# A change to a kernel

A Trainium2 kernel in raw Bass. Each change is traced through the code before it is run; then its result is given, and at the end why.

## The inputs

From the reference program:

~~~python
D_MODEL = 1024
BATCH = 1
SEQ = 512
DEPTH = 1
D_MIX = D_MODEL
GLA_WIDTH = D_MIX // 2
GLA_HEADS = 4
GLA_DV = GLA_WIDTH // GLA_HEADS
GLA_DK = GLA_DV // 2
GLA_KW = GLA_HEADS * GLA_DK
GLA_GATE_RANK = 16
GLA_TAU = 16.0
GLA_CHUNK = 64
ATT_WIDTH = D_MIX - GLA_WIDTH
ATT_HEADS = 8
ATT_HD = ATT_WIDTH // ATT_HEADS
ROT_DIM = ATT_HD // 4
ROPE_THETA = 500000.0
DILATED_PATTERNS = ((128, 1), (512, 4), (2048, 16))
ATT_BLOCK = 128
D_FF = 2816
EPS = 1e-6
IN_SIZES = (GLA_KW, GLA_KW, GLA_WIDTH, GLA_WIDTH, GLA_GATE_RANK, ATT_WIDTH, ATT_WIDTH, ATT_WIDTH)
D_IN = GLA_KW * 2 + GLA_WIDTH * 2 + GLA_GATE_RANK + ATT_WIDTH * 3
kernel_name = "hymba_gla_dilated_macaron_layer"
_drawn_inputs = setup_inputs
def setup_inputs(seed: int = 0) -> dict:
    key = jax.random.key(seed)
    ks = jax.random.split(key, 20)
    f32 = jnp.float32
    def nrm(k, shape, fan_in):
        return jax.random.normal(k, shape, f32) * (fan_in ** -0.5)
    def gain(k, shape):
        return 1.0 + 0.02 * jax.random.normal(k, shape, f32)
    x = jax.random.normal(ks[0], (BATCH, SEQ, D_MODEL), f32)
    positions = jnp.broadcast_to(jnp.arange(SEQ, dtype=jnp.int32)[None, :], (BATCH, SEQ))
    return {
        "x": x,
        "positions": positions,
        "ffn1_norm": gain(ks[1], (DEPTH, D_MODEL)),
        "ffn1_w1": nrm(ks[2], (DEPTH, D_MODEL, D_FF), D_MODEL),
        "ffn1_w3": nrm(ks[3], (DEPTH, D_MODEL, D_FF), D_MODEL),
        "ffn1_w2": nrm(ks[4], (DEPTH, D_FF, D_MODEL), D_FF),
        "mix_norm": gain(ks[5], (DEPTH, D_MODEL)),
        "w_in": nrm(ks[6], (DEPTH, D_MODEL, D_IN), D_MODEL),
        "gla_w_a2": nrm(ks[7], (DEPTH, GLA_GATE_RANK, GLA_KW), GLA_GATE_RANK),
        "gla_b_a": 0.01 * jax.random.normal(ks[8], (DEPTH, GLA_KW), f32),
        "gla_out_norm": gain(ks[9], (DEPTH, GLA_WIDTH)),
        "att_out_norm": gain(ks[10], (DEPTH, ATT_WIDTH)),
        "w_out": nrm(ks[11], (DEPTH, D_MIX, D_MODEL), D_MIX),
        "ffn2_norm": gain(ks[12], (DEPTH, D_MODEL)),
        "ffn2_w1": nrm(ks[13], (DEPTH, D_MODEL, D_FF), D_MODEL),
        "ffn2_w3": nrm(ks[14], (DEPTH, D_MODEL, D_FF), D_MODEL),
        "ffn2_w2": nrm(ks[15], (DEPTH, D_FF, D_MODEL), D_FF),
        "final_norm": gain(ks[16], (D_MODEL,)),
    }
def setup_inputs(seed=0):
    import zlib
    import numpy as np
    out = dict(_drawn_inputs(seed))
    spreads = {}
    factors = {'ffn1_norm': 4.655,
     'gla_b_a': 25.91,
     'gla_out_norm': 156.916,
     'att_out_norm': 87.273,
     'ffn2_norm': 25.359,
     'final_norm': 23.348}
    for name, (base, spread) in spreads.items():
        noise = np.random.default_rng([zlib.crc32(name.encode()), seed]).standard_normal(out[name].shape)
        drawn = base * np.exp(spread * noise) if base else spread * noise
        out[name] = __import__('jax').numpy.asarray(drawn.astype(out[name].dtype))
    for name, factor in factors.items():
        out[name] = (out[name] * factor).astype(out[name].dtype)
    return out
~~~

## The kernel

This version passes the check below. Parts that the changes do not touch are left out, as marked.

~~~python
import math
from contextlib import ExitStack
import numpy as np
import concourse.bass as bass
from concourse import mybir
F32 = mybir.dt.float32
F32R = mybir.dt.float32r
I32 = mybir.dt.int32
U32 = mybir.dt.uint32
ALU = mybir.AluOpType
ACT = mybir.ActivationFunctionType
P = 128
D = 1024
S = 512
KC = D // P
ST = S // P
# ... lines 17 to 19 left out
GLA_W, GLA_H, GLA_DV, GLA_DK, GLA_KW, GLA_RANK, CHUNK = 512, 4, 128, 64, 256, 16, 64
ATT_W, ATT_H, HD, ROT = 512, 8, 64, 16
# ... lines 22 to 26 left out
T_GQ, T_GK, T_GR, T_AQ, T_AK, T_GA = 0, 2, 4, 8, 9, 16
UP_W, A_W, V_W = 2 * D, 2 * D, 4 * S
# ... lines 29 to 31 left out
GA_COLS = 32
MIX_TILES = 1 + 16 + 8 + 8
BANK_CREDIT = 4
# ... lines 35 to 40 left out
PAIRS = KC // 2
# ... lines 42 to 44 left out
G_FFN1, G_MIX, G_FFN2, G_FINAL, G_GLA, G_ATT, G_BA = 0, 8, 16, 24, 32, 36, 40
N_GAINS = 42
# ... lines 47 to 51 left out
PER_PAIR = len(ATT_TILES)
ATT_STEPS = PER_PAIR * ATT_H // 2
HALF = S // 2
PROB_BUFS = 3
MOVES = 16
# ... lines 57 to 64 stand in the diff
MAGIC = 1.5 * 2.0 ** 23
TWO_PI = (6.28125, 0.00193500518798828125, 2 * math.pi - 6.28125 - 0.00193500518798828125)
SCORE_SCALE = HD ** -0.5
FAR = -1e30
def layer_program(nc, xw_dram, positions, gains_in, up1, down1, w_proj, w_ga, w_v, w_a2, w_o, up2, down2,
                  const_in, masks_in, final_gain, out):
    ctx = ExitStack()
    with ctx:
        def sb(name, shape, dt=F32, scope=ctx):
            return scope.enter_context(nc.sbuf_tensor(name, shape, dt))
        def sem(name):
            return ctx.enter_context(nc.semaphore(name))
# ... lines 77 to 88 left out
        projT = sb("projT", [P, 17, S], F32, mix_low)
# ... lines 90 to 95 left out
        cat_lo = sb("cat_lo", [P, GLA_H, S], F32R, cat_low)
        sb("over_cat_lo", [P, 17 - T_GR - GLA_H, S], F32, cat_low)
        cat_hi = sb("cat_hi", [P, GLA_H, S], F32R, cat_low)
# ... lines 99 to 107 left out
        w_hi = [sb(f"w_hi{j}", [P, UP_W], F32R) for j in range(2)]
        w_lo = [sb(f"w_lo{j}", [P, UP_W], F32R) for j in range(2)]
# ... lines 110 to 115 left out
        gains = sb("gains", [P, N_GAINS, 1])
        credit = sb("credit", [P, 1])
        wa2 = sb("wa2", [P, GLA_KW])
        rstd = sb("rstd", [P, S])
# ... lines 120 to 162 left out
        att_g = [sb(f"att_g{g}", [P, S], F32, late) for g in range(GLA_H)]
# ... lines 164 to 166 left out
        wa2_lo = sb("wa2_lo", [P, GLA_KW], F32R, late)
        late.close()
        late = ExitStack()
        spread_halves = [sb(f"spread{j}", [P, S], F32R, late)[:] for j in range(2)]
# ... lines 171 to 177 stand in the diff
        spare_chunk = PARTS[0][1] - 1
        att_sum_halves = h_hi[:, 5, :], h_lo[:, 5, :]
        sum_halves = [(hidden_mem[n][0][:, spare_chunk, :], hidden_mem[n][1][:, spare_chunk, :]) for n in (1, 1, 2)]
        ps = [ctx.enter_context(nc.psum_tensor(f"bank{b}", [P, S], F32)) for b in range(8)]
# ... lines 182 to 205 left out
        w_split = sem("w_split")
# ... lines 207 to 220 left out
        tile_out = sem("tile_out")
        v_half = sem("v_half")
        h_free = sem("h_free")
# ... lines 224 to 257 left out
        pt_out = sem("pt_out")
# ... lines 259 to 266 left out
        k_moved = sem("k_moved")
        dve_scaled = sem("dve_scaled")
        act_scaled = sem("act_scaled")
        cat_round = sem("cat_round")
# ... lines 271 to 284 stand in the diff
        gla_rstd = sem("gla_rstd")
        gla_spread_done = sem("gla_spread_done")
        og_rows = sem("og_rows")
        gla_half = sem("gla_half")
# ... lines 289 to 313 left out
        U_LAST = 2 * FFN_UNITS + MIX_UNITS - KC
# ... lines 315 to 321 left out
        def slot_of(u):
            return first_half[u] % 2
        def split_count(u):
            return first_half[u] + (u in sevens) + 1
# ... lines 326 to 331 left out
        def spare(lo, hi, step=1):
            return x[:, lo:hi:step, S:S + 2 * P]
# ... lines 334 to 343 left out
                u0, t0 = u0 + KC, t0 + KC
            return out
        def hidden(phase):
# ... lines 347 to 352 stand in the diff
            return x[:, lo // (2 * P):hi // (2 * P), S:S + 2 * P]
        def quarters(tokens):
            return tokens.rearrange("p (a f) -> p a f", f=2 * P)
# ... lines 356 to 380 left out
        def _(sp):
            def load(u, i, src):
                if not (isinstance(i, int) and u + 2 * i < 2):
                    sp.wait_ge(w_split, split_count(u - 2) if isinstance(i, int) else first_half[u] - 1 + 2 * i)
# ... lines 385 to 412 left out
            sp.wait_ge(tile_out, BANK_CREDIT + FFN_TILES - KC)
# ... lines 414 to 431 left out
        def _(pool):
# ... lines 433 to 443 left out
            for table, quarter in ((rope_s, 0.0), (rope_c, 0.25)):
# ... lines 445 to 454 left out
                last = nc.gpsimd.tensor_scalar(table[:], table[:], 3.1415925, -3.1415925, ALU.min, ALU.max)
# ... lines 456 to 462 left out
        def _(act):
# ... lines 464 to 480 left out
            def round_half(m):
                u, side = halves[m]
                if u in sevens:
                    round_raw(u, side)
                    round_sums(u, side)
                else:
                    split(u, 0, unit_size(u))
            def split_next(u, i, tiles):
                if isinstance(i, int):
                    u, i = u + 2 * i, 0
                    if split_count(u) + 1 < len(halves):
                        act.wait_ge(tile_done, tiles)
                        round_half(split_count(u) + 1)
                else:
                    act.wait_ge(tile_done, tiles)
                    split(u + 2, i, unit_size(u + 2))
            def round_h(layer, m, col):
                nc.scalar.activation(h_hi[:, m, :], x[:, m, 0:S], ACT.Copy,
                                     scale=gains[:, col + m, :]).then_inc(h_round, 1)
            def square_x(layer, m):
                act.wait_ge(sq_added, 9 * (layer - 1) + 1 + m)
                act.nop(nofuse=True)
                nc.scalar.activation(square[:], x[:, m, 0:S], ACT.Square).then_inc(sq_done, 1)
# ... lines 504 to 670 left out
            U, T = U_MIX - 1, T_MIX
# ... lines 672 to 709 left out
            def move_tile(n, w):
                t = T + 17 + 2 * n + w
                act.wait_ge(tile_done, t + 1)
                act.wait_ge(tile_out, BANK_CREDIT + t)
                nc.scalar.activation(projT[:, T_AQ + 2 * n + w, :], ps[w][:], ACT.Copy).then_inc(tile_out, 1)
# ... lines 715 to 722 left out
            nc.scalar.activation(sq_gla[0], ps[4][:], ACT.Ln, bias=const[:, C_EPS:C_EPS + 1],
                                 scale=1.0 / GLA_DV).then_inc(gla_ln, 1)
            act.wait_ge(gla_ln, 1)
            nc.scalar.activation(sq_gla[0], sq_gla[0], ACT.Exp, scale=-0.5).then_inc(gla_rstd, 1)
            act.wait_ge(gla_rstd, 1)
            nc.scalar.activation(spread_halves[0], sq_gla[0], ACT.Copy).then_inc(spread_round, 1)
            def exp_scores(s):
                for e in range(2):
                    act.wait_ge(s_masked, 2 * s + e + 1)
                    for i, cols in strips(s):
                        q = stat(s, i, e)
                        strip = probs[s % PROB_BUFS][e][:, cols]
                        ins = nc.scalar.activation(strip, strip, ACT.Exp, bias=negm[:, q:q + 1], scale=-1.0,
                                                   accum_out=den[:, q:q + 1])
                    ins.then_inc(exp_done, 1)
            def round_quarter(u, q, tiles):
# ... lines 739 to 742 left out
                nc.scalar.activation(w_hi[slot_of(u)][:, cols], raw[u % 2][:, cols],
                                     ACT.Copy).then_inc(quarter_round if q < 3 else w_round, 1)
            def scale_scalar(s):
                act.wait_ge(rden_done, s + 1)
                for e in range(2):
                    if on_scalar(s, e):
                        for i, cols in strips(s):
                            q = stat(s, i, e)
                            strip = probs[s % PROB_BUFS][e][:, cols]
                            ins = nc.scalar.activation(strip, strip, ACT.Copy, scale=rden[:, q:q + 1])
                        ins.then_inc(act_scaled, 1)
            def move_probsT(s):
                width = strip_width(s)
                for e in range(2):
# ... lines 757 to 760 left out
                    nc.scalar.activation(probsT[s % 2][e][:, 0:width], ps[2 + e][:, 0:width], ACT.Copy).then_inc(pt_out, 1)
            def high_concat(g):
                act.wait_ge(gla_half, g + 1)
                nc.scalar.activation(cat_hi[:, g, :], o_gla[g][:], ACT.Copy).then_inc(cat_round, 1)
# ... lines 765 to 772 stand in the diff
                if k in TILE_STEPS:
                    tile = 2 + TILE_STEPS.index(k)
                    move_tile(tile // 2, tile % 2)
                if k == 8:
                    scale_scalar(k - 1)
                    move_probsT(k - 2)
                if k < ATT_STEPS:
                    exp_scores(k)
                if 1 <= k <= ATT_STEPS and k != 8 and on_scalar(k - 1, 1):
# ... lines 782 to 784 left out
                if k in (1, 4):
                    n = (1, 4).index(k) + 1
                    split_next(U + 9 + n, 0, T + 19 + 2 * n)
                if 7 <= k < 11:
                    round_quarter(U + 14, k - 7, T + 25)
                if 1 <= k <= GLA_H:
                    high_concat(k - 1)
                if k in (7, 10, 12):
                    high_heads((7, 10, 12).index(k))
            nc.scalar.activation(credit[:], ones[:, 0:1], ACT.Ln)
# ... lines 795 to 812 stand in the diff
            act.wait_ge(h_free, 1)
            round_h(2, 6, G_FFN2)
            act.wait_ge(tile_out, BANK_CREDIT + TO + 8)
            round_h(2, 7, G_FFN2)
            square_x(2, 7)
# ... lines 818 to 825 left out
            for t in range(ST):
# ... lines 827 to 835 left out
                nc.scalar.activation(nrm[:, 1, t:t + 1], tok_sq[:, 2 * t + 1:2 * t + 2], ACT.Sqrt,
                                     bias=tok_ms[:, t:t + 1], scale=1.0 / D).then_inc(tok_root, 1)
            act.wait_ge(tok_rstd, ST)
            act.wait_ge(tok_weighed, 1)
            for q in range(2):
                cols = slice(q * HALF, q * HALF + HALF)
                nc.scalar.activation(x_tok[:, ST - 1, cols], ffn_mem[2][3][:, cols], ACT.Copy,
                                     scale=nrm[:, 1, ST - 1:ST]).then_inc(fin_last, 1)
# ... lines 844 to 848 left out
        def _(dve):
            def split(u, i, size):
                dve.wait_ge(w_round, first_half[u] + 1 + 2 * i)
                nc.vector.tensor_tensor(w_lo[slot_of(u)][:, 0:size], raw[u % 2][:, 0:size],
                                        w_hi[slot_of(u)][:, 0:size].bitcast(F32), ALU.subtract).then_inc(w_split, 1)
            def quads(cols):
                return cols.rearrange("p (a f) -> p a f", f=2 * P)
            def add_blocks(u):
# ... lines 857 to 859 left out
                if s:
                    dve.wait_ge(w_split, first_half[sevens[s - 1]] + 2)
                a22, a21 = quads(r[:, B22_AT:B22_AT + QUAD]), quads(r[:, B21_AT:B21_AT + QUAD])
                a11, a12 = quads(r[:, B11_AT:B11_AT + QUAD]), quads(r[:, B12_AT:B12_AT + QUAD])
                nc.vector.tensor_tensor(spare(0, 2), a22, a21, ALU.add).then_inc(w_sums, 1)
                nc.vector.tensor_tensor(spare(4, 6), a11, a21, ALU.add).then_inc(w_sums, 1)
                dve.wait_ge(w_sums, 4 * s + 2)
                nc.vector.tensor_tensor(spare(2, 4), spare(0, 2), a11, ALU.add).then_inc(w_sums, 1)
                dve.wait_ge(w_sums, 4 * s + 3)
                nc.vector.tensor_tensor(spare(6, 8), spare(2, 4), a12, ALU.add).then_inc(w_sums, 1)
            def low_half(m):
# ... lines 871 to 874 left out
                s, hi, lo = sevens.index(u), w_hi[m % 2], w_lo[m % 2]
# ... lines 876 to 892 left out
            def split_next(u, i):
                if isinstance(i, int):
                    m = split_count(u + 2 * i) + 1
                    if m < len(halves):
                        split_half(m)
                else:
                    split(u + 2, i, unit_size(u + 2))
# ... lines 900 to 909 left out
            def low_squares(n):
                dve.wait_ge(sq_round, n + 1)
                high, low = sum_halves[n]
# ... lines 913 to 1100 left out
            U, T = U_MIX - 1, T_MIX
# ... lines 1102 to 1105 left out
            for p in range(2):
                dve.wait_ge(z_done, p + 1)
                nc.vector.tensor_tensor(gt[0][p][:], ps[5 - p][:], rstd[:], ALU.mult).then_inc(z_scaled, 1)
# ... lines 1109 to 1119 left out
            def rotate(n):
                t = T_AQ + n
                dve.wait_ge(tile_out, BANK_CREDIT + T + 17 + n + 1)
# ... lines 1123 to 1132 left out
            def rotated(n):
# ... lines 1134 to 1136 left out
                nc.vector.tensor_tensor(projT[:, t, :], projT[:, t, :], (square, sumsq)[n % 2][:],
                                        ALU.add).then_inc(rope_done, 1)
            def mask_scores(s):
                for e in range(2):
# ... lines 1141 to 1143 left out
                    for i, cols in strips(s):
                        q = stat(s, i, e)
                        ins = nc.vector.tensor_tensor_reduce(
# ... lines 1147 to 1149 left out
                    ins.then_inc(s_masked, 1)
            def split_quarter(u, q):
# ... lines 1152 to 1156 left out
                ins = nc.vector.tensor_tensor(w_lo[slot_of(u)][:, cols], raw[u % 2][:, cols],
                                              w_hi[slot_of(u)][:, cols].bitcast(F32), ALU.subtract)
                if q == 3:
                    ins.then_inc(w_split, 1)
            def scale_probs(s):
# ... lines 1162 to 1166 left out
                for e in range(2):
                    if not on_scalar(s, e):
                        for i, cols in strips(s):
                            q = stat(s, i, e)
# ... lines 1171 to 1181 stand in the diff
                    dve.wait_ge(att_summed, p - 1)
                nc.vector.tensor_tensor(sq_att[0], sq_att[0], sq_att[p], ALU.add).then_inc(att_summed, 1)
            def low_att_squares():
                dve.wait_ge(att_sq_round, 1)
                high, low = att_sum_halves
                nc.vector.tensor_tensor(low, sq_att[0], high.bitcast(F32), ALU.subtract).then_inc(att_sq_split, 1)
            def gla_cumsum(p):
                dve.wait_ge(log_done, p + 1)
                chain(nc.vector.scalar_tensor_tensor(gt[0][p][:], gt[0][p][:], 0.0, gt[1][p][:], ALU.min, ALU.subtract))
                nc.vector.tensor_tensor_scan(gt[1][p][:], masks[:, M_SCAN:M_SCAN + S], gt[0][p][:], 0.0,
                                             ALU.mult, ALU.add).then_inc(b_done, 1)
            def gla_decay(p):
# ... lines 1194 to 1197 left out
                nc.vector.tensor_tensor(square[:].rearrange("p (c t) -> p c t", t=CHUNK),
                                        b[:, :, CHUNK - 1:CHUNK].broadcast_to([P, NCH, CHUNK]), b,
                                        ALU.subtract).then_inc(tail_done, 1)
            def gla_scale(p):
                dve.wait_ge(et_done, p + 1)
                nc.vector.tensor_tensor(gt[1][p][:], projT[:, T_GK + p, :], gt[1][p][:], ALU.mult).then_inc(gla_ready, 1)
# ... lines 1204 to 1207 left out
            def gla_scores_out(g, bank):
                dve.wait_ge(ag_done, g + 1)
                nc.vector.copy_predicated(att_g[g][:], masks[:, M_TRI:M_TRI + S].bitcast(U32),
                                          ps[bank][:]).then_inc(ag_out, 1)
            def gla_states():
                dve.wait_ge(u_done, 2 * (NCH - 1))
                for c in range(NCH - 1):
                    for p in range(2):
                        u = ps[4 + 2 * p + c % 2][:, (c // 2) * P:(c // 2 + 1) * P]
                        if c == 0:
                            ins = nc.vector.tensor_copy(state[p][:, 1, :], u)
                        else:
                            dve.wait_ge(state_done, 2 * c + p - 1)
                            ins = nc.vector.scalar_tensor_tensor(
                                state[p][:, c + 1, :], state[p][:, c, :],
                                gt[0][p][:, c * CHUNK + CHUNK - 1:c * CHUNK + CHUNK], u, ALU.mult, ALU.add)
                        ins.then_inc(state_done, 1)
            def gate_gains():
                dve.wait_ge(gr_done, 4)
                for g in range(GLA_H):
                    tile = projT[:, T_GR + g, :]
                    nc.vector.tensor_scalar(tile, tile, gains[:, G_GLA + g, :], None, ALU.mult).then_inc(gr_gained, 1)
            def gla_gated_output(g):
                dve.wait_ge(gr_gained, g + 1)
                dve.wait_ge(og_squared, g + 1)
                nc.vector.tensor_tensor(o_gla[g][:], ps[4 + g][:], projT[:, T_GR + g, :], ALU.mult).then_inc(og_gated, 1)
            def low_spread():
                dve.wait_ge(spread_round, 1)
                high, low = spread_halves
                nc.vector.tensor_tensor(low, sq_gla[0], high.bitcast(F32), ALU.subtract).then_inc(spread_split, 1)
# ... lines 1238 to 1242 left out
            def low_concat(g, low, tile, high):
                dve.wait_ge(gla_half, g + 1)
                dve.wait_ge(cat_round, g + 1)
                nc.vector.tensor_tensor(low, tile, high.bitcast(F32), ALU.subtract).then_inc(cat_ready, 1)
# ... lines 1247 to 1319 left out
            nc.vector.tensor_tensor(rope_c[:], rope_c[:], rstd[:], ALU.mult).then_inc(rope_scaled, 1)
# ... lines 1321 to 1338 left out
            for t in range(ST):
                dve.wait_ge(tile_done, T + 13 + t + 1)
# ... lines 1341 to 1357 left out
            for k in range(ATT_STEPS + 1):
# ... lines 1359 to 1361 left out
                if k < ATT_STEPS:
# ... lines 1363 to 1367 left out
                if rotates:
                    rotate(2 + TILE_STEPS.index(k))
                if rotates and k < 5:
                    rotated(2 + TILE_STEPS.index(k))
                if 2 <= k < 2 + GLA_H:
                    g = k - 2
                    low_concat(g, cat_lo[:, g, :], o_gla[g][:], cat_hi[:, g, :])
                if k in (1, 4):
# ... lines 1376 to 1416 stand in the diff
                    add_square(2, m - 1)
            dve.wait_ge(tile_out, BANK_CREDIT + TO + KC)
            low_h(16 + KC - 1, KC - 1, G_FFN2)
# ... lines 1420 to 1430 left out
        def _(pe):
            def product(out, a_hi, a_lo, b_hi, b_lo, first, last):
                nc.tensor.matmul(out, a_hi, b_hi, start=first, stop=False)
                nc.tensor.matmul(out, a_hi, b_lo, start=False, stop=False)
                return nc.tensor.matmul(out, a_lo, b_hi, start=False, stop=last)
            def tile_of(slot, w, bank, order=range(KC), wait=None, base=0, hidden_g=None, col_of=proj_col):
                m_hi, m_lo = hidden_g or (h_hi, h_lo)
                for pos, k in enumerate(order):
                    if wait is not None:
                        pe.wait_ge(wait, base + pos + 1)
                    col = col_of(w, k) if hidden_g is None else k * P
                    last = product(ps[bank][:], w_hi[slot][:, col:col + P], w_lo[slot][:, col:col + P],
                                   m_hi[:, k, :], m_lo[:, k, :], pos == 0, pos == len(order) - 1)
                last.then_inc(tile_done, 1)
            def channel_sums(n, bank):
                pe.wait_ge(ones_rounded, 1)
                pe.wait_ge(sq_split, n + 1)
                high, low = sum_halves[n]
                nc.tensor.matmul(ps[bank][:], ones_r[:], high, start=True, stop=False)
                nc.tensor.matmul(ps[bank][:], ones_r[:], low, start=False, stop=True).then_inc(sums_done, 1)
            def ffn(layer, base, tbase, g_hi, g_lo, gate, prod):
                gb, sums = FT * (layer // 2), tok_sums[1 + layer // 2]
                for kind, u0, t0, n, a in ffn_phases(base, tbase):
                    if in_tokens(layer, kind, a):
                        continue
                    def eight(f):
                        first = layer and a == 0 and f == 0
                        pe.wait_ge(w_split, split_count(u0 + f))
                        for w in range(2):
                            t = t0 + 2 * f + w
                            if not u0 + f == 2:
                                pe.wait_ge(tile_out, t + BANK_CREDIT - 3)
                            tile_of(slot_of(u0 + f), w, 2 * (f % 2) + w, wait=h_ready if first and w == 0 else None,
                                    base=8 * layer, col_of=up_col)
                            if first and w == 1:
                                pe.wait_ge(sq_added, 9 * layer)
                                pe.wait_ge(tile_out, BANK_CREDIT + t0)
                                channel_sums(NORM[layer], 6)
                    def seven(f):
# ... lines 1470 to 1472 left out
                        def term(out, side, at, tokens, start=False):
                            hi, lo = w_hi[(m + side) % 2], w_lo[(m + side) % 2]
                            for p in range(PAIRS):
# ... lines 1476 to 1480 left out
                                last = nc.tensor.matmul(out, lo[:, cols], both[:, 0, :], start=False, stop=p == PAIRS - 1,
# ... lines 1482 to 1503 left out
                    def first_unit():
# ... lines 1505 to 1509 left out
                        for k in range(KC):
                            weights_ready(k, first_round, w_round)
                            pe.wait_ge(h_round, k + 1)
                            for w in range(2):
                                col = (2 * k + w) * P
# ... lines 1515 to 1654 left out
            def project_heads(n, w, half, chunks=None):
# ... lines 1656 to 1659 left out
                slot = slot_of(U + 9 + n)
                for c in chunks:
                    col = (w * KC + c) * P
                    last = product(ps[w][:], w_hi[slot][:, col:col + P], w_lo[slot][:, col:col + P],
# ... lines 1664 to 1686 left out
            def gla_sums():
                pe.wait_ge(og_squared, GLA_H)
                pe.wait_ge(og_gated, 1)
                for g in range(GLA_H):
                    last = nc.tensor.matmul(ps[4][32 * g:32 * g + 32, :], ones[:, 0:32], sq_gla[g], start=True, stop=True)
                last.then_inc(gla_sums_done, 1)
            def gla_spread():
                pe.wait_ge(spread_split, 1)
                pe.wait_ge(og_gated, GLA_H)
                for low in range(2):
                    for g in range(GLA_H):
                        row = slice(32 * g, 32 * g + 1)
                        ins = nc.tensor.matmul(ps[4 + g][:], ones_r[row, :], spread_halves[low][row, :],
                                               start=not low, stop=bool(low), skip_group_check=True)
                        if low:
                            ins.then_inc(gla_spread_done, 1)
            pe.wait_ge(ag_out, GLA_H)
# ... lines 1704 to 1721 left out
            def scores(s):
# ... lines 1723 to 1729 left out
                for i, cols in strips(s):
                    pieces = 2 if i else 1
                    width = P * (i + 1) // pieces
                    for c in range(pieces):
                        for e in range(2):
                            r = HD * e
                            last = nc.tensor.matmul(ps[4 + e][:, cols.start + c * width:cols.start + (c + 1) * width],
                                                    projT[r:r + HD, T_AQ + 2 * p, i * P:(i + 1) * P],
                                                    projT[r:r + HD, T_AK + 2 * p, c * width:(c + 1) * width],
                                                    start=True, stop=True)
                            if i == strips(s)[-1][0] and c == pieces - 1:
                                last.then_inc(s_done, 1)
            def transpose_probs(s):
                for e in range(2):
                    q = 2 * s + e
                    pe.wait_ge(act_scaled if on_scalar(s, e) else dve_scaled, scaled_count(s, e))
                    if s:
                        pe.wait_ge(pt_out, q - 1)
                    else:
                        pe.wait_ge(tile_out, BANK_CREDIT + T + 17)
                    for j in range(strip_width(s) // P):
                        last = nc.tensor.transpose(ps[2 + e][:, j * P:(j + 1) * P],
                                                   probs[s % PROB_BUFS][e][:, j * P:(j + 1) * P], ident)
                    last.then_inc(pt_done, 1)
            def weigh_values(s):
# ... lines 1755 to 1761 stand in the diff
                pe.wait_ge(pt_out, 2 * s + 2)
                for i, cols in strips(s):
                    for j in range(i + 1):
                        for e in range(2):
                            h, at = 2 * p + e, cols.start + j * P
                            last = nc.tensor.matmul(ps[6 + p % 2][HD * e:HD * (e + 1), i * P:(i + 1) * P],
                                                    att_values(j, h), probsT[s % 2][e][:, at:at + P],
# ... lines 1769 to 1804 stand in the diff
                    scores(k)
                for h in range(len(HEAD_STEPS)):
                    if HEAD_STEPS[h] == k:
                        project_heads((h + 2) // 4 + 1, (h + 2) % 4 // 2, (h + 2) % 2)
                for h in range(len(PART_STEPS)):
                    if PART_STEPS[h] == k:
                        gla_part(h // 2, h % 2)
                if 2 <= k < ATT_STEPS + 2:
# ... lines 1813 to 1836 stand in the diff
                tok, slot, col = slice(t * P, (t + 1) * P), slot_of(U_LAST + k // 2), k % 2 * D + half * S
                return product(last_bank(t, half)[:], g_hi[:, k, tok], g_lo[:, k, tok], w_hi[slot][:, col:col + S],
                               w_lo[slot][:, col:col + S], k == 0, k == LAST_KC - 1)
            pe.wait_ge(tile_out, BANK_CREDIT + T_LAST - 2 * LAST_KC)
            for k in range(LAST_KC - STAIR):
                if k % 2 == 0:
                    pe.wait_ge(w_split, split_count(U_LAST + k // 2))
                pe.wait_ge(g_ready, FT + PARTS[1][0] + k + 1)
                for t in range(ST):
                    if k == 0 and t >= 2:
                        pe.wait_ge(tile_out, BANK_CREDIT + T_LAST - 2 * (3 - t))
                    for half in range(2):
                        ins = last_product(t, half, k)
                if k % 2:
                    ins.then_inc(unit_done, 1)
            pe.wait_ge(w_split, split_count(U_LAST + LAST_UNITS - 2))
# ... lines 1853 to 1857 left out
            pe.wait_ge(w_split, split_count(U_LAST + LAST_UNITS - 1))
            for t in range(ST):
                for half in range(2):
                    for k in range(LAST_KC - (2 if t < 2 else 4), LAST_KC):
                        ins = last_product(t, half, k)
                    ins.then_inc(tile_done, 1)
def _constants():
# ... lines 1865 to 1879 left out
    c[:, C_SGN] = np.where(dim < ROT // 2, -1.0, np.where(dim < ROT, 1.0, 0.0))
    return c, masks
def _blocks(w, width=P):
    k, n = w.shape
    return w.reshape(k // P, P, n // width, width).transpose(2, 1, 0, 3).reshape(n // width, P, k // P * width)
def kernel(x, positions, ffn1_norm, ffn1_w1, ffn1_w3, ffn1_w2, mix_norm, w_in, gla_w_a2, gla_b_a, gla_out_norm,
           att_out_norm, w_out, ffn2_norm, ffn2_w1, ffn2_w3, ffn2_w2, final_norm):
    import concourse.bacc as bacc
    from concourse.bass_utils import run_bass_kernel_spmd
    def col(v):
        return np.asarray(v).reshape(-1, P).T
    def ffn(w1, w3, w2):
        gates, ups = (_blocks(np.asarray(v)[0]).reshape(FT, P, PAIRS, 2, P) for v in (w1, w3))
        up = np.concatenate([ups[:, :, :, 1], ups[:, :, :, 0], gates[:, :, :, 0], gates[:, :, :, 1]], axis=2)
        up = up.reshape(FT, P, UP_W)
        w2 = np.asarray(w2)[0]
        return up, [_blocks(w2[a * P:b * P]) for a, b in PARTS]
# ... lines 1897 to 1902 stand in the diff
    up1, (d1a, d1b) = ffn(ffn1_w1, ffn1_w3, ffn1_w2)
    first = np.stack([_blocks(np.asarray(v)[0])[0].reshape(P, KC, P) for v in (ffn1_w1, ffn1_w3)])
    first = first.transpose(2, 1, 0, 3).reshape(KC, P, 2 * P)
    up2, (d2a, _) = ffn(ffn2_w1, ffn2_w3, ffn2_w2)
    d2b = np.asarray(ffn2_w2)[0][PARTS[1][0] * P:].reshape(LAST_UNITS, 2, P, D).transpose(0, 2, 1, 3)
    d2b = d2b.reshape(LAST_UNITS, P, 2 * D)
    arrays = {
        "xw": np.concatenate([np.asarray(x)[0].T.reshape(KC, P, S), first], axis=2),
        "positions": np.asarray(positions).reshape(1, S),
        "gains": np.concatenate([col(v) for v in (ffn1_norm, mix_norm, ffn2_norm, final_norm, gla_out_norm,
                                                  att_out_norm, gla_b_a)], axis=1),
        "up1": up1, "down1a": d1a, "down1b": d1b,
        "w_proj": pairs(np.concatenate([_blocks(w[:, c:c + n]) for c, n in
                                        [(GQ, GLA_KW), (GK, GLA_KW), (GR, GLA_W)] +
                                        [(c + P * n, P) for n in range(4) for c in (AQ, AK)]])),
# ... lines 1918 to 1924 stand in the diff
    }
    arrays = {k: np.ascontiguousarray(v) for k, v in arrays.items()}
    nc = bacc.Bacc("TRN2", target_bir_lowering=False, num_devices=1)
    ap = {k: nc.dram_tensor("in_" + k, v.shape, mybir.dt.from_np(v.dtype), kind="ExternalInput").ap() for k, v in arrays.items()}
    out = nc.dram_tensor("out", (ST, P, D), F32, kind="ExternalOutput").ap()
    layer_program(nc, ap["xw"], ap["positions"], ap["gains"], ap["up1"], (ap["down1a"], ap["down1b"]), ap["w_proj"],
                  ap["w_ga"], ap["w_v"], ap["w_a2"], ap["w_o"], ap["up2"], (ap["down2a"], ap["down2b"]),
                  ap["const"], ap["masks"], ap["final_gain"], out)
    r = run_bass_kernel_spmd(nc, [{"in_" + k: v for k, v in arrays.items()}], core_ids=[0])
    return r.results[0]["out"].reshape(1, S, D)
~~~

## The check

Each version is built for the chip and then run in the instruction-level simulator with its race detector on. The run must end, and the outputs must be finite and agree with the reference within bounds. A version can fail by a data race, a semaphore race, a deadlock, NaN or inf, wrong values, a read of memory that it has not written, or a refusal by the build. The simulator fills memory that was never written with NaN and refuses most reads of bytes that still belong to an earlier tile. The race detector takes semaphore waits and drains, with what follows from them, as order. Queue order serves between TensorE's matmuls and transposes, except in the row-tile case below; on another engine it does not order a compute instruction's write after an earlier compute instruction's read, whatever the distance. It also counts as data races, when nothing orders them, two engines on one PSUM bank and 32-partition quadrant, reads included; two matmuls from different row tiles of one tiling mode into one bank and quadrant; and two Pool instructions in which different Q7 cores both read or both write the same 16 partitions, the cores being counted from each operand's start partition. A wait on an engine's compute instruction covers its earlier compute instructions. Most reads of SBUF or PSUM bytes last written under another tensor's name are refused, padding included.

## Change 1, to the kernel above

~~~diff
--- before.py
+++ after.py
@@ -57,8 +57,8 @@
 MOVES_BEFORE = {2: range(0, 5), 3: range(5, 11), 4: range(11, MOVES)}
 SHARED_FROM = 8
 NORM = {0: 0, 2: 2}
-GLA_BANKS = (0, 1, 4, 5)
-ATT_BANKS = (6, 2, 3, 7)
+OUT_BANKS = (0, 1, 4, 5, 2, 3, 6, 7)
+OUT_GROUP = 4
 TILE_STEPS = (0, 1, 2, 4, 5, 7)
 HEAD_STEPS = (0, 0, 1, 1, 2, 3, 4, 4, 5, 6)
 PART_STEPS = (7, 8, 10, 11, 12, 13, 13, 14)
@@ -171,7 +171,6 @@
         late.close()
         mix.close()
         sq_att = [projT[:, T_GQ + p, :] for p in range(4)]
-        out_part = [projT[:, T_AQ + j, :] for j in range(2)]
         o_gla = [gt[1][0], gt[1][1], gt[2][0], gt[2][1]]
         sq_gla = [projT[:, T_GK, :], projT[:, T_GK + 1, :], gt[0][0][:], gt[0][1][:]]
         ffn_mem[2], (x_tok, tok_sq, tok_ms, x_blocks) = ffn_memory(2)
@@ -271,14 +270,14 @@
         cat_ready = sem("cat_ready")
         att_round = sem("att_round")
         att_ready = sem("att_ready")
+        att_raw = sem("att_raw")
+        att_scaled = sem("att_scaled")
         att_squared = sem("att_squared")
         att_summed = sem("att_summed")
         att_sums_done = sem("att_sums_done")
         att_ln = sem("att_ln")
         att_rstd = sem("att_rstd")
         gla_part_done = sem("gla_part_done")
-        gla_part_out = sem("gla_part_out")
-        att_part = sem("att_part")
         og_squared = sem("og_squared")
         gla_sums_done = sem("gla_sums_done")
         gla_ln = sem("gla_ln")
@@ -347,6 +346,8 @@
             return next(b - a for a, b in PARTS if a == phase[4])
         def head_tiles(p):
             return (o_hi[:, p, :], o_lo[:, p, :]) if p < 2 else (h_hi[:, 4 + p, :], h_lo[:, 4 + p, :])
+        def head_raw(p):
+            return projT[:, T_AQ + 2 * p, :]
         def att_values(t, h):
             return x[:, 2 * t + h // 4, S + HD * (h % 4):S + HD * (h % 4 + 1)]
         def final_gains(lo, hi):
@@ -765,8 +766,11 @@
             def high_heads(p):
                 act.wait_ge(pv_done, PER_PAIR * (p + 1))
                 nc.scalar.activation(sq_att[p], ps[6 + p % 2][:], ACT.Square).then_inc(att_squared, 1)
-                nc.scalar.activation(head_tiles(p)[0], ps[6 + p % 2][:], ACT.Copy,
-                                     scale=gains[:, G_ATT + p, :]).then_inc(att_round, 1)
+                nc.scalar.activation(head_raw(p), ps[6 + p % 2][:], ACT.Copy,
+                                     scale=gains[:, G_ATT + p, :]).then_inc(att_raw, 1)
+            def round_heads(p):
+                act.wait_ge(att_scaled, p + 1)
+                nc.scalar.activation(head_tiles(p)[0], head_raw(p), ACT.Copy).then_inc(att_round, 1)
             move_tile(0, 1)
             split_next(U + 9, 0, T + 19)
             for k in range(ATT_STEPS + 2):
@@ -795,18 +799,24 @@
             high_heads(3)
             act.wait_ge(att_summed, 3)
             nc.scalar.activation(att_sum_halves[0], sq_att[0], ACT.Copy).then_inc(att_sq_round, 1)
+            UO, TO = U + 13, T + 25
+            act.wait_ge(gla_part_done, OUT_GROUP)
+            round_half(split_count(UO) + 1)
             act.wait_ge(att_sums_done, 1)
             nc.scalar.activation(rstd[:], ps[7][:], ACT.Ln, bias=const[:, C_EPS:C_EPS + 1],
                                  scale=1.0 / ATT_W).then_inc(att_ln, 1)
             act.wait_ge(att_ln, 1)
             nc.scalar.activation(rstd[:], rstd[:], ACT.Exp, scale=-0.5).then_inc(att_rstd, 1)
-            UO, TO = U + 13, T + 25
-            for n in range(3):
-                split_next(UO + n, 0, TO + 2 * n + 2)
-                for m in (2 * n, 2 * n + 1):
-                    act.wait_ge(tile_out, BANK_CREDIT + TO + m + 1)
-                    round_h(2, m, G_FFN2)
-                    square_x(2, m)
+            for p in range(ATT_H // 2):
+                round_heads(p)
+            act.wait_ge(gla_part_done, 2 * OUT_GROUP)
+            round_half(split_count(UO + 1) + 1)
+            for m in range(6):
+                act.wait_ge(tile_out, BANK_CREDIT + TO + m + 1)
+                round_h(2, m, G_FFN2)
+                square_x(2, m)
+                if m == OUT_GROUP - 1:
+                    split_next(UO + 2, 0, TO + OUT_GROUP)
             scale_pair(2, 0)
             act.wait_ge(tile_out, BANK_CREDIT + TO + 7)
             square_x(2, 6)
@@ -1171,11 +1181,13 @@
                             strip = probs[s % PROB_BUFS][e][:, cols]
                             ins = nc.vector.tensor_scalar(strip, strip, rden[:, q:q + 1], None, ALU.mult)
                         ins.then_inc(dve_scaled, 1)
+            def scale_heads(p):
+                dve.wait_ge(att_raw, p + 1)
+                nc.vector.tensor_tensor(head_raw(p), head_raw(p), rstd[:], ALU.mult).then_inc(att_scaled, 1)
             def low_heads(p):
                 dve.wait_ge(att_round, p + 1)
                 high, low = head_tiles(p)
-                nc.vector.scalar_tensor_tensor(low, ps[6 + p % 2][:], gains[:, G_ATT + p, :], high.bitcast(F32),
-                                               ALU.mult, ALU.subtract).then_inc(att_ready, 1)
+                nc.vector.tensor_tensor(low, head_raw(p), high.bitcast(F32), ALU.subtract).then_inc(att_ready, 1)
             def add_heads(p):
                 dve.wait_ge(att_squared, p + 1)
                 if p > 1:
@@ -1376,41 +1388,28 @@
                     split_next(U + 10 + (1, 4).index(k), 0)
                 if 8 <= k < 12:
                     split_quarter(U + 14, k - 8)
-                if k in (8, 11, 12):
-                    low_heads((8, 11, 12).index(k))
                 if k == 12:
                     add_heads(1)
                     add_heads(2)
-            def add_gla(m):
-                dve.wait_ge(gla_part_done, m + 1)
-                nc.vector.tensor_tensor(x[:, m, 0:S], x[:, m, 0:S], ps[GLA_BANKS[m % 4]][:], ALU.add).then_inc(gla_part_out, 1)
-            add_gla(0)
-            add_gla(1)
-            low_heads(3)
             add_heads(3)
-            add_gla(2)
             low_att_squares()
-            add_gla(3)
+            UO, TO = U + 13, T + 25
+            split_next(UO, 0)
             clear_sums()
-            UO, TO = U + 13, T + 25
+            dve.wait_ge(att_rstd, 1)
+            scale_heads(0)
+            for p in range(1, ATT_H // 2):
+                scale_heads(p)
+                low_heads(p - 1)
+            low_heads(ATT_H // 2 - 1)
+            split_next(UO + 1, 0)
             for m in range(KC):
-                if m == 1:
-                    split_next(UO, 0)
                 if m == KC - 1:
                     low_h(16 + 6, 6, G_FFN2)
-                if m >= 4:
-                    add_gla(m)
-                if m == 0:
-                    dve.wait_ge(att_rstd, 1)
                 dve.wait_ge(tile_done, TO + m + 1)
-                if m >= 2:
-                    dve.wait_ge(tile_out, BANK_CREDIT + TO + m - 1)
-                nc.vector.tensor_tensor(out_part[m % 2], ps[ATT_BANKS[m % 4]][:], rstd[:], ALU.mult).then_inc(att_part, 1)
-                dve.wait_ge(gla_part_out, m + 1)
-                dve.wait_ge(att_part, m + 1)
-                nc.vector.tensor_tensor(x[:, m, 0:S], x[:, m, 0:S], out_part[m % 2], ALU.add).then_inc(tile_out, 1)
-                if m in (3, 5):
-                    split_next(UO + m // 2, 0)
+                nc.vector.tensor_tensor(x[:, m, 0:S], x[:, m, 0:S], ps[OUT_BANKS[m]][:], ALU.add).then_inc(tile_out, 1)
+                if m == OUT_GROUP - 1:
+                    split_next(UO + 2, 0)
                 if 1 <= m <= 6:
                     low_h(16 + m - 1, m - 1, G_FFN2)
                 if m:
@@ -1755,7 +1754,7 @@
                 p = s // PER_PAIR
                 if s % PER_PAIR == 0:
                     if p >= 2:
-                        pe.wait_ge(att_ready, p - 1)
+                        pe.wait_ge(att_raw, p - 1)
                         pe.wait_ge(att_squared, p - 1)
                     else:
                         pe.wait_ge(gla_half, 4)
@@ -1769,36 +1768,41 @@
                                                     start=j == 0, stop=j == i, skip_group_check=True)
                 last.then_inc(pv_done, 1)
             UO, TO = U + 13, T + 25
-            def chunk(m, k, bank, hi, lo, first, last):
-                w, slot = m % 2, slot_of(UO + m // 2)
-                col = (w * KC + k) * P
-                return product(ps[bank][:], w_hi[slot][:, col:col + P], w_lo[slot][:, col:col + P], hi, lo, first, last)
+            def out_unit(m, k):
+                return UO + m // OUT_GROUP + 2 * (k // GLA_H)
+            def chunk(m, k, hi, lo):
+                slot, col = slot_of(out_unit(m, k)), (m % OUT_GROUP * GLA_H + k % GLA_H) * P
+                return product(ps[OUT_BANKS[m]][:], w_hi[slot][:, col:col + P], w_lo[slot][:, col:col + P], hi, lo,
+                               k == 0, k == KC - 1)
             def gla_part(m, half):
                 if half == 0:
-                    pe.wait_ge(w_split, split_count(UO + m // 2))
+                    pe.wait_ge(w_split, split_count(out_unit(m, 0)))
                     if m < 2:
                         pe.wait_ge(tile_out, BANK_CREDIT + T + 23 + m + 1)
                     elif m < 4:
                         pe.wait_ge(s_masked, 2 * ATT_STEPS + m - 3)
+                    elif m < 6:
+                        pe.wait_ge(pt_out, 2 * ATT_STEPS + m - 5)
                     else:
-                        pe.wait_ge(gla_part_out, m - 3)
+                        pe.wait_ge(att_raw, m - 3)
+                        pe.wait_ge(att_squared, m - 3)
+                        if m == 7:
+                            pe.wait_ge(att_ln, 1)
                 for k in (2 * half, 2 * half + 1):
                     if m == 0:
                         pe.wait_ge(cat_ready, k + 1)
-                    ins = chunk(m, k, GLA_BANKS[m % 4], cat_hi[:, k, :], cat_lo[:, k, :], k == 0, k == 3)
+                    ins = chunk(m, k, cat_hi[:, k, :], cat_lo[:, k, :])
                 if half:
                     ins.then_inc(gla_part_done, 1)
-            def heads_part(m, pairs):
-                if m >= 4 and pairs[0] == 0:
-                    pe.wait_ge(att_part, m - 3)
-                for p in pairs:
-                    if m == 0:
-                        pe.wait_ge(att_ready, p + 1)
-                    hi, lo = head_tiles(p)
-                    ins = chunk(m, 4 + p, ATT_BANKS[m % 4], hi, lo, p == 0, p == 3)
-                    if m == KC - 1 and p == 2:
-                        ins.then_inc(h_free, 1)
-                if pairs[-1] == 3:
+            def heads_part(m, p):
+                if p == 0:
+                    pe.wait_ge(w_split, split_count(out_unit(m, GLA_H)))
+                if m == 0:
+                    pe.wait_ge(att_ready, p + 1)
+                ins = chunk(m, GLA_H + p, *head_tiles(p))
+                if m == KC - 1 and p == 2:
+                    ins.then_inc(h_free, 1)
+                if p == 3:
                     ins.then_inc(tile_done, 1)
             for k in range(ATT_STEPS + 3):
                 if k < ATT_STEPS:
@@ -1813,24 +1817,24 @@
                     transpose_probs(k - 2)
                 if k >= 3:
                     weigh_values(k - 3)
-            pe.wait_ge(att_squared, 3)
-            pe.wait_ge(att_ready, 3)
-            heads_part(0, (0, 1, 2))
-            heads_part(0, (3,))
-            pe.wait_ge(pt_out, 2 * ATT_STEPS)
-            heads_part(1, (0, 1))
+            gla_part(4, 0)
+            gla_part(4, 1)
+            gla_part(5, 0)
+            pe.wait_ge(att_raw, 4)
             pe.wait_ge(att_squared, 4)
             pe.wait_ge(att_sq_split, 1)
             nc.tensor.matmul(ps[7][:], ones_r[:], att_sum_halves[0], start=True, stop=False)
             nc.tensor.matmul(ps[7][:], ones_r[:], att_sum_halves[1], start=False, stop=True).then_inc(att_sums_done, 1)
-            heads_part(1, (2, 3))
-            heads_part(2, range(4))
-            pe.wait_ge(att_ln, 1)
-            heads_part(3, range(4))
-            for m in range(4, KC):
+            gla_part(5, 1)
+            for m in range(6, KC):
                 gla_part(m, 0)
                 gla_part(m, 1)
-                heads_part(m, range(4))
+            for p in range(ATT_H // 2):
+                for m in range(2):
+                    heads_part(m, p)
+            for m in range(2, KC):
+                for p in range(ATT_H // 2):
+                    heads_part(m, p)
             ffn(2, U_FFN2, T_FFN2, *ffn_mem[2])
             g_hi, g_lo = ffn_mem[2][0:2]
             def last_product(t, half, k):
@@ -1897,6 +1901,9 @@
     def pairs(b):
         n, p, w = b.shape
         return b.reshape(n // 2, 2, p, w).transpose(0, 2, 1, 3).reshape(n // 2, p, 2 * w)
+    def quads(b):
+        b = b.reshape(2, OUT_GROUP, P, 2, GLA_H * P)
+        return b.transpose(3, 0, 2, 1, 4).reshape(4, P, OUT_GROUP * GLA_H * P)
     def values(w):
         return w.reshape(2, 4, P, S).transpose(0, 2, 1, 3).reshape(2, P, 4 * S)
     w = np.asarray(w_in)[0]
@@ -1918,7 +1925,7 @@
         "w_ga": _blocks(np.pad(w[:, GA:GA + GLA_RANK], ((0, 0), (0, GA_COLS - GLA_RANK))), GA_COLS)[0],
         "w_v": np.concatenate([values(w[:, GV:GV + GLA_W]), values(w[:, AV:AV + ATT_W])]),
         "w_a2": np.tile(np.pad(np.asarray(gla_w_a2)[0], ((0, GA_COLS - GLA_RANK), (0, 0))), (P // GA_COLS, 1)),
-        "w_o": pairs(_blocks(np.asarray(w_out)[0])),
+        "w_o": quads(_blocks(np.asarray(w_out)[0])),
         "up2": up2, "down2a": d2a, "down2b": d2b,
         "const": _constants()[0], "masks": _constants()[1],
         "final_gain": np.asarray(final_norm).reshape(1, D),
~~~

### Trace

1. The hunks, in order.
- Constants: `GLA_BANKS`/`ATT_BANKS` become `OUT_BANKS = (0, 1, 4, 5, 2, 3, 6, 7)` and `OUT_GROUP = 4`, one bank per output tile m.
- Memory: `out_part` goes. `head_raw(p)` is `projT[:, T_AQ + 2 * p, :]`, tiles 8, 10, 12, 14.
- Semaphores: `att_raw` and `att_scaled` come; `gla_part_out` and `att_part` go.
- Scalar: `high_heads` writes `head_raw`; `round_heads` rounds later; the output-stage order of weight rounding, `round_h` and `square_x` changes.
- Vector: `scale_heads` is new, `low_heads` reads `head_raw`, `add_gla` is removed, and the m loop is rewritten with `split_next(UO + 2, 0)` at m = 3.
- Tensor: `weigh_values` waits on `att_raw`; `out_unit`, `chunk`, `gla_part`, `heads_part` and the order of calls change.
- Host: `w_o` is packed by `quads`.

2. Does the host packing match `chunk`? `_blocks` gives 8 output tiles of [128, 8·128]. `quads` reshapes to (group, m%4, P, k-half, 512) and transposes to (k-half, group, P, m%4, 512), so unit index = 2·(k//4) + m//4 and column = (m%4·4 + k%4)·128. `out_unit` and `col` compute the same. Unit width is 2048 = `UP_W`. It matches.

3. Are the banks free when `gla_part` writes them?
- m = 0, 1 (banks 0, 1) keep the `tile_out` wait. m = 2, 3 (banks 4, 5) wait for the last `s_masked`.
- m = 4 (bank 2) waits `pt_out` 2·ATT_STEPS − 1, m = 5 (bank 3) 2·ATT_STEPS. `move_probsT` reads `ps[2 + e]` and increments once per e, so the last e = 0 and e = 1 reads are covered.
- m = 6 (bank 6) waits `att_raw` 3 and `att_squared` 3, covering both scalar reads for p = 2.
- m = 7 (bank 7) waits 4 of each and `att_ln` 1, covering p = 3 and the Ln that reads the sums.
Vector no longer reads banks 6 or 7 in `low_heads`, so dropping `att_ready` from `weigh_values` loses nothing.

4. Is `head_raw` safe to overwrite? `scores` reads `T_AQ + 2 * p` for pair p. `high_heads(p)` waits `pv_done` for that pair, issued by TensorE after those scores. The Trainium skill's tensor engine page says matmuls start and complete in program order, so those reads are finished. The bytes are written and read under the name `projT`, written by `att_raw` before `scale_heads`, and handed over by `att_scaled` to `round_heads` and by `att_round` to `low_heads`. `low_heads(p)` on Vector also reads Vector's own scaled data, ordered through `att_scaled` to Scalar and `att_round` back. Closed.

5. Is `rstd` ready? `dve.wait_ge(att_rstd, 1)` stands before `scale_heads(0)`. All operands of the new tensor_tensor are in SBUF and F32, and both inputs start at partition 0. Legal.

6. Does the front of the output stage hang? Scalar waits `gla_part_done` 4, given by the step loop's last `gla_part(3, 1)`, and rounds UO+2. Vector's `split_next(UO, 0)` takes that rounding. TensorE runs parts 4 and 5, waits `att_sq_split` (Vector, before its `split_next`), and gives `att_sums_done`. Scalar gives `att_ln` and `att_rstd`. Vector scales head 0, then scales 1 and takes low 0, and so on; Scalar's `round_heads` needs only `att_scaled`. TensorE part 7 needs only `att_ln`, so `gla_part_done` reaches 8 and Scalar rounds UO+3. Vector's `split_next(UO + 1, 0)` follows. No cycle up to here.

7. Are the weight slots free? UO+2 is rounded after parts 0 to 3 finished, the only users of UO. UO+3 follows parts 4 to 7. UO+4 follows `tile_done` TO+4, after the head parts of m = 0 to 3, the only users of UO+2. All covered.

8. Now the m loops of Scalar and Vector. Scalar per m: wait `tile_out` BANK_CREDIT+TO+m+1, `round_h(2, m)`, `square_x(2, m)`, and only then, at m = 3, `split_next(UO + 2, 0, TO + OUT_GROUP)`. Vector per m: wait `tile_done`, add into x with `tile_out`, at m = 3 `split_next(UO + 2, 0)`, then `low_h` of m − 1, then `add_square(2, m - 1)`.

What does `square_x(2, m)` need? `act.wait_ge(sq_added, 9 * (layer - 1) + 1 + m)`, hence 10 + m. TensorE's layer-2 `channel_sums` waits `sq_added` 9·2 = 18. With the last add the 18th, `add_square(2, j)` brings 11 + j. The body of `add_square` is left out, but this fits one clear plus eight adds a layer, and `square` is a single buffer, so square m must wait for the add of square m − 1.

Trips:
- m = 0: Scalar needs 10, which exists after `clear_sums`; square 0 is made.
- m = 1: Vector does its add, `low_h` 0, `add_square(2, 0)` → 11; Scalar makes square 1.
- m = 2: `add_square(2, 1)` → 12; Scalar makes square 2.
- m = 3: Vector adds, increments `tile_out`, enters `split_next(UO + 2, 0)`. Scalar passes `tile_out`, does `round_h(2, 3)`, and in `square_x(2, 3)` needs 13, which only `add_square(2, 2)` gives.

9. Does Vector's `split_next` really need Scalar? It calls `split_half` for the half of UO+4. Its low part subtracts the rounded `w_hi`; the printed `split` waits `w_round`, `first_half[u] + 1 + 2 * i`, though `low_half`'s own wait is left out. The rounding of UO+4 is issued by Scalar's `split_next(UO + 2, ...)`, which stands behind `square_x(2, 3)`. Vector's `add_square(2, 2)` stands behind its own `split_next`. Scalar waits for Vector and Vector for Scalar: a cycle.

10. Did the old order have it? Old Scalar called `split_next(UO + 1, ...)` before squares 2 and 3, and `split_next(UO + 2, ...)` before squares 4 and 5. Old Vector's calls at m = 3 and 5 therefore met roundings already ahead of the needed squares. The cycle comes from moving Vector's `split_next(UO + 2, 0)` from m = 5 to m = 3, ahead of `add_square(2, 2)`.

11. The remaining places: `h_free` fires after m = 7, p = 2, the last read of head tile 2 in `h_hi[:, 6]`, and `round_h(2, 6)` waits for it. `att_sum_halves` in `h_hi[:, 5]` is read before `round_h(2, 5)`. The body of `clear_sums` is not printed. No earlier fault appears.

12. Weighing: banks, slots, packing and the head path close. The wait cycle at m = 3 holds on every schedule, since each engine issues its stream in order. The remaining doubt lies in the unprinted bodies of `add_square` and `low_half`. The forecast is a deadlock among Scalar (`sq_added` 13) and Vector (`w_round` for UO+4).

Verdict before the run: it deadlocks (chance of passing: 5 in 100).

### Result

The version deadlocked.

~~~text
DeadlockException: Deadlock detected!
simulate(): machine quiescent with 7 timeline(s) still parked — deadlock:
  Core 0: ACT waits for DVE, DVE waits for ACT.
  The program has branches, so an instruction said to be still to come may never run.
  Core 0: ACT is stuck at I-1446 (EventSemaphore, just before kernel.py:504): sq_added (Sem152) is 12 and must be >= 13. DVE I-3382 (TensorTensor, kernel.py:919) would add 1, but comes 3 instructions after I-3377, where DVE is stuck; 6 more instructions would add to it.
  Core 0: DVE is stuck at I-3377 (TensorTensor, kernel.py:862): w_round (Sem130) is 71 and must be >= 72. ACT I-1450 (Activation, kernel.py:467) would add 1, but comes 3 instructions after I-1446, where ACT is stuck; 48 more instructions would add to it.
  Core 0: PE is stuck at I-7839 (EventSemaphore, just before kernel.py:1432): w_split (Sem131) is 71 and must be >= 72. DVE I-3377 (TensorTensor, kernel.py:862) would add 1, but DVE is stuck at it; 48 more instructions would add to it.
  Core 0: SP is stuck at I-276 (DMACopy, kernel.py:386): w_split (Sem131) is 71 and must be >= 72. DVE I-3377 (TensorTensor, kernel.py:862) would add 1, but DVE is stuck at it; 48 more instructions would add to it.
  Core 0: PL is stuck at I-10179 (EventSemaphore, just after kernel.py:462): barrier_Pool_Activation_PE_DVE_SP_gather (Sem96) is 0 and must be >= 4. SP I-10176 (Drain, just after kernel.py:430) would add 1, but comes 45 instructions after I-276, where SP is stuck; 3 more instructions would add to it.
~~~

## Trying a fix

Steps 8 to 10 found it: `sq_added` stuck at 12 of 13 is `square_x(2, 3)`, and `w_round` 71 of 72 is Vector's split of UO+4. Scalar's rounding must precede that square; its `tile_done` wait needs no square, and Vector's order stays intact.

~~~diff
--- before.py
+++ after.py
@@ -815,7 +815,7 @@
                 act.wait_ge(tile_out, BANK_CREDIT + TO + m + 1)
                 round_h(2, m, G_FFN2)
-                square_x(2, m)
                 if m == OUT_GROUP - 1:
                     split_next(UO + 2, 0, TO + OUT_GROUP)
+                square_x(2, m)
             scale_pair(2, 0)
             act.wait_ge(tile_out, BANK_CREDIT + TO + 7)
~~~

At m = 3 Scalar rounds UO+4 right after `round_h(2, 3)`. Vector then splits it, takes `low_h` 2 and `add_square(2, 2)`, which releases the square. The slot's readers are covered by `tile_done` TO+4, and no count changes. A race or wrong value in the following feed-forward could have been hidden, since the first run stopped before it; banks 0 to 3 and 6 seem covered by its `tile_out` waits. Chance of passing: 87 in 100.

The patched version passed the check.

The run confirms that the cycle at m = 3 is gone and that the later feed-forward passes in the simulator, not on a chip. The patch cures the fault, adds no wait, and gives up only the issue of square 3 ahead of the rounding of UO+4. Vector's `split_next(UO + 2, 0)` could instead have moved behind `add_square(2, m - 1)`; no run tried that.

## Why change 1 failed

The deciding rule is issue order: an engine takes the waits and increments of its stream in order, so an increment behind a blocked wait cannot release the other engine. Before the change, Scalar issued each unit's rounding ahead of the squares of its pair of tiles and Vector took the low half at the second tile of that pair (m = 1, 3, 5), so Vector's low half never waited on a rounding that stood behind a square Vector had still to release. A chip would hang too (not run): the Trainium skill's page on debugging hangs names an unsatisfiable set of semaphore waits as a cause.

The trace in hindsight. The trace's forecast was right. Steps 8 and 9 decided it, and they hold. Step 6 is loose in one place: it runs part 5 whole before the `att_sq_split` wait, while the code issues `gla_part(5, 1)` after the sums; this changes nothing. Step 8's placing of the `add_square` increments and step 9's wait inside `split_half` rested on left-out lines; the message bears both out. Step 10 rightly blames the moved Vector call. The pass of the patched version supports, in the simulator, the closings on packing, banks and slots in steps 2 to 7.

To carry over. When a change moves a wait or an increment in one engine's stream, list the waits and increments of the engines that wait on each other in issue order, and look for a cycle in which every increment waited for stands behind its own engine's blocked wait. One increment behind a wait is harmless where the increment that ends that wait does not depend on it: in the patched version `add_square(2, 2)` still stands behind Vector's wait for the rounding.
